# A change to a kernel

A Trainium2 kernel in raw Bass. Each change is traced through the code before it is run; then its result is given, and at the end why.

## The inputs

From the reference program:

~~~python
D_MODEL = 1024
BATCH = 1
SEQ = 256
DEPTH = 2
GRID_W = 64
CTX_LEN = 256
HEAD_DIM = 64
ROPE_THETA = 10000.0
NORM_EPS = 1e-6
NEG_INF = -1e30
A_HEADS = 4
A_KV_HEADS = 2
WINDOW = 128
A_BLOCK = 128
SSD_HEADS = 4
SSD_HEAD_DIM = 64
SSD_GROUPS = 2
SSD_STATE = 64
SSD_CHUNK = 128
SSD_CONV = 4
LRU_WIDTH = 256
LRU_BLOCKS = 4
LRU_BLOCK_DIM = LRU_WIDTH // LRU_BLOCKS
LRU_CONV = 4
LRU_C = 8.0
D_HEADS = 4
D_KV_HEADS = 2
Q_BLOCK = 128
N_EXPERTS = 64
N_EXPERT_GROUPS = 8
TOPK_GROUPS = 4
TOP_K = 8
EXPERT_HIDDEN = 256
SHARED_HIDDEN = 256
ROUTED_SCALE = 2.5
MOE_BLOCK = 128
A_Q = A_HEADS * HEAD_DIM
A_KV = A_KV_HEADS * HEAD_DIM
SSD_INNER = SSD_HEADS * SSD_HEAD_DIM
SSD_BC = SSD_GROUPS * SSD_STATE
SSD_CONV_CH = SSD_INNER + 2 * SSD_BC
D_Q = D_HEADS * HEAD_DIM
D_KV = D_KV_HEADS * HEAD_DIM
IN_SPLITS = (A_Q, A_KV, A_KV,
             SSD_INNER, SSD_INNER, SSD_BC, SSD_BC, SSD_HEADS, SSD_HEADS,
             LRU_WIDTH, LRU_WIDTH,
             D_Q, D_KV, D_KV)
~~~

The reference program's inputs, by name, type and shape:

~~~text
x: float32 [1, 256, 1024]
c: float32 [1, 1024]
ctx: float32 [1, 256, 1024]
c_ctx: float32 [1024]
w_ada: float32 [2, 1024, 6144]
b_ada: float32 [2, 6144]
g_mix_pre: float32 [2, 1024]
g_mix_post: float32 [2, 1024]
g_ffn_pre: float32 [2, 1024]
g_ffn_post: float32 [2, 1024]
w_in: float32 [2, 1024, 2312]
w_out: float32 [2, 1024, 1024]
a_sink: float32 [2, 4]
ssd_conv_w: float32 [2, 4, 512]
ssd_conv_b: float32 [2, 512]
ssd_dt_bias: float32 [2, 2, 4]
ssd_a_log: float32 [2, 2, 4]
ssd_d: float32 [2, 4]
ssd_norm: float32 [2, 256]
lru_conv_w: float32 [2, 4, 256]
lru_conv_b: float32 [2, 256]
lru_w_a: float32 [2, 2, 4, 64, 64]
lru_b_a: float32 [2, 2, 256]
lru_w_i: float32 [2, 2, 4, 64, 64]
lru_b_i: float32 [2, 2, 256]
lru_lambda: float32 [2, 2, 256]
d_q_norm: float32 [2, 64]
d_k_norm: float32 [2, 64]
router_w: float32 [2, 1024, 64]
router_bias: float32 [2, 64]
exp_w_gate: float32 [2, 64, 1024, 256]
exp_w_up: float32 [2, 64, 1024, 256]
exp_w_down: float32 [2, 64, 256, 1024]
sh_w_gate: float32 [2, 1024, 256]
sh_w_up: float32 [2, 1024, 256]
sh_w_down: float32 [2, 256, 1024]
~~~

## The kernel

This version passes the check below. Parts that the changes do not touch are left out, as marked.

~~~python
from contextlib import ExitStack
import concourse.bass as bass
from concourse import mybir
F32 = mybir.dt.float32
BF16 = mybir.dt.bfloat16
I32 = mybir.dt.int32
U32 = mybir.dt.uint32
ALU = mybir.AluOpType
ACT = mybir.ActivationFunctionType
AX = mybir.AxisListType.X
P = 128
DM = 1024
SEQ = 256
CTX = 256
T = CTX + SEQ
NT = T // P
# ... lines 17 to 19 left out
NE = 64
TOPK = 8
HID = 256
SLOTS = 64
# ... lines 24 to 28 left out
LRU_C = 8.0
C_A, C_Z, C_XBC, C_DT, C_LRU, C_D = 0, 512, 768, 1280, 1288, 1800
# ... lines 31 to 37 stand in the diff
for _n, _w in CONST:
    COFF[_n] = _o
    _o += _w
CKEEP = COFF["triS"]
def build(nc, I, out):
    ctx = ExitStack()
    with ctx:
        arena = ctx.enter_context(nc.sbuf_tensor("arena", [P, 53200], F32))
# ... lines 46 to 51 left out
        def at(off, *shape):
            n = 1
            for s in shape:
                n *= s
            v = arena[:, off:off + n]
            if len(shape) == 1:
                return v
            names = "abcd"[:len(shape)]
            return v.rearrange("p (" + " ".join(names) + ") -> p " + " ".join(names),
                               **{k: s for k, s in zip(names[1:], shape[1:])})
        def at16(off, *shape):
            n = 1
            for s in shape:
                n *= s
            v = arena[:, off:off + (n + 1) // 2].bitcast(BF16)
            if len(shape) == 1:
                return v
            names = "abcd"[:len(shape)]
            return v.rearrange("p (" + " ".join(names) + ") -> p " + " ".join(names),
                               **{k: s for k, s in zip(names[1:], shape[1:])})
# ... lines 72 to 76 left out
        rPROJ = region(9284)
        rXC = region(2048)
        rXT = region(1536)
        rC = region(CKEEP)
# ... lines 81 to 83 left out
        rMisc = region(300)
        X = at(rX, NT, DM)
        H = at(rH, NT, DM)
# ... lines 87 to 89 left out
        ring = [rRING + 6144 * k for k in range(3)]
# ... lines 91 to 117 left out
        PTB = [at(rPROJ + 5152 + 1536 + 512 * k, 512) for k in range(2)]
        JUNK = at(rXC, DM)
        OTMP = [at(rXC + 1024 + 512 * k, 512) for k in range(2)]
        IDENT = at(rC + COFF["ident"], P)
        TRIU = at(rC + COFF["triU"], P)
        TRIL = at(rC + COFF["triL"], P)
        IOTA = at(rC + COFF["iota"], P)
# ... lines 125 to 130 stand in the diff
        SSDN = at(o, 256); o += 256
        GQK = at(o, 6, HD); o += 384
        RW = at(o, 8, NE); o += 512
        RB = at(o, NE); o += 64
# ... lines 135 to 162 left out
        MX = at(o + 236, 3, 4)
        CT2 = CT
# ... lines 165 to 170 stand in the diff
        SEL = at(o, NT, NE); o += 256
        TOP = at(o, NT, NG, 8); o += 256
        MR = at(o, NT, NE); o += 256
        CI = at(o, NT, NE); o += 256
        GG = at(o, NT, NE); o += 256
        KV = at16(o, NT, NE, 3); o += 384
# ... lines 177 to 181 left out
        CNT = at(o, NE); o += 64
        NB = at(o, NE); o += 64
        PEND = at(o, NE); o += 64
        PST = at(o, NE); o += 64
        LE = at(o, NE); o += 64
# ... lines 187 to 213 stand in the diff
        SGT = at(rMOD + 1536, T)
        assert o <= rXT + 1536
        KV_DVE = 4
        DG = at(rHT, NT, TOPK - KV_DVE, P)
        YK = [at(rRING + 8192 * k, TOPK, DM) for k in range(2)]
# ... lines 219 to 225 stand in the diff
            s = ctx.enter_context(nc.semaphore(name))
            sems.append(s)
            return s
        sp_land = [sem(f"sp_land{k}") for k in range(3)]
# ... lines 230 to 246 left out
        pool_hr = sem("pool_hr")
        pool_g = [sem("pool_g0"), sem("pool_g1")]
        pool_s = [sem("pool_s0"), sem("pool_s1")]
        pool_go = sem("pool_go")
# ... lines 251 to 273 left out
        pe_rk = sem("pe_rk")
        pe_row = sem("pe_row")
# ... lines 276 to 282 stand in the diff
        pe_pv = sem("pe_pv")
        a_ss = sem("a_ss")
# ... lines 285 to 303 left out
        a_pt = sem("a_pt")
        a_so = sem("a_so")
# ... lines 306 to 312 stand in the diff
        a_fs = sem("a_fs")
        v_q = sem("v_q")
        v_ada = sem("v_ada")
        v_m64 = sem("v_m64")
# ... lines 317 to 322 stand in the diff
        v_u = sem("v_u")
        v_ld = sem("v_ld")
# ... lines 325 to 343 left out
        v_sel = sem("v_sel")
        v_eb = sem("v_eb")
# ... lines 346 to 351 stand in the diff
        v_yk = sem("v_yk")
        v_dg = sem("v_dg")
# ... lines 354 to 373 left out
        with nc.Block() as block:
            @block.sync
            def _(sp):
                for t in range(2):
                    sp.dma_start(X[:, t, :], I["ctx"][0, t * P:(t + 1) * P, :]).then_inc(sp_land[0], 16)
                    sp.dma_start(X[:, 2 + t, :], I["x"][0, t * P:(t + 1) * P, :]).then_inc(sp_land[0], 16)
                sp.dma_start(at(rC, CKEEP), I["consts"][:, 0:CKEEP]).then_inc(sp_land[1], 16)
                sp.dma_start(CRAW, I["consts"][:, CKEEP:CW].rearrange("p (a b) -> p a b", a=3)).then_inc(sp_land[1], 16)
                sp.dma_start(HC[:, 0, :], I["c_ctx"].rearrange("(p c) -> p c", c=8)).then_inc(sp_land[2], 16)
                sp.dma_start(HC[:, 1, :], I["c"][0].rearrange("(p c) -> p c", c=8)).then_inc(sp_land[2], 16)
                sp.wait_ge(sp_land[0], 64)
            @block.scalar
            def _(act):
                act.wait_ge(sp_land[2], 32)
                act.activation(SILC, HC.rearrange("p s c -> p c s"), ACT.Silu).then_inc(a_z, 1)
                act.wait_ge(a_z, 1)
            @block.vector
            def _(dve):
                dve.wait_ge(sp_land[1], 32)
                dve.tensor_copy(IDB, IDENT).then_inc(v_q, 1)
# ... lines 394 to 411 left out
        for l in range(DEPTH):
          last = l == DEPTH - 1
          TS = (2, 3) if last else (0, 1, 2, 3)
          NTS = len(TS)
          T0 = TS[0]
# ... lines 417 to 424 left out
          with nc.Block() as block:
            @block.sync
            def _(sp):
# ... lines 428 to 430 left out
                for n in range(N_STATIC):
# ... lines 432 to 434 left out
                    if n < P_PROJ:
                        sp.dma_start(at(ring[k], 8, 512), w_ada[:, :, n * 512:(n + 1) * 512]).then_inc(sp_land[k], 16)
                    elif n == P_PROJ:
                        sp.dma_start(at(ring[k], 8, 264)[:, :, 0:256], w_in[:, :, C_Z:C_Z + 256]).then_inc(sp_land[k], 16)
                        sp.dma_start(at(ring[k], 8, 264)[:, :, 256:264], w_in[:, :, C_DT:C_DT + 8]).then_inc(sp_land[k], 16)
                    elif n < P_ADA2:
                        c0 = (C_LRU, C_XBC, C_A, C_D)[n - P_PROJ - 1]
                        sp.dma_start(at(ring[k], 8, 512), w_in[:, :, c0:c0 + 512]).then_inc(sp_land[k], 16)
                    elif n < P_OUT:
                        w, c0 = ada2_width[n - P_ADA2], 2 * DM + 768 * (n - P_ADA2)
                        sp.dma_start(at(ring[k], 8, w), w_ada[:, :, c0:c0 + w]).then_inc(sp_land[k], 16)
                    elif n < P_SH:
                        sp.dma_start(at(ring[k], 8, 512), w_out[:, :, (n - P_OUT) * 512:(n - P_OUT + 1) * 512]).then_inc(sp_land[k], 16)
                    else:
                        w = at(ring[k], 2, 8, HID)
                        sp.dma_start(w[:, 0], lay("sh_w_gate", l).rearrange("(p c) n -> p c n", c=8)).then_inc(sp_land[k], 16)
                        sp.dma_start(w[:, 1], lay("sh_w_up", l).rearrange("(p c) n -> p c n", c=8)).then_inc(sp_land[k], 16)
                        sp.dma_start(at(ring[k] + 4096, 2, DM), lay("sh_w_down", l).rearrange("(c p) n -> p c n", c=2)).then_inc(sp_land[k], 16)
                eg = I["exp_w_gate"].rearrange("l e k n -> (l e) k n")
# ... lines 454 to 467 stand in the diff
                    sp.sem_inc(sp_go, 1)
                    sp.wait_ge(pe_gu, used + 1)
                    sp.sem_inc(sp_go, 1)
                    load_up(i * 3 + (3 + u), u)
                    sp.wait_ge(pe_dn, used + 1)
                    sp.sem_inc(sp_go, 1)
# ... lines 474 to 483 left out
                for k in range(3):
                    sp.wait_ge(sp_land[k], base_land[k] + 48 * ((NE - 1 - k) // 3 + 1))
                pairs = sp.value_load(NPR[0:1, 0:1], min_val=1, max_val=MAXB // 2 + 1)
                for u in range(2):
                    sp.wait_ge(pool_s[u], pairs * 16 + 16)
                sp.wait_ge(pe_dn, pairs * 2 + 1)
                sp.sem_inc(sp_go, 1)
                sp.wait_ge(pe_gu, pairs * 2 + 2)
# ... lines 492 to 497 left out
            def _(pool):
# ... lines 499 to 505 left out
                if last:
                    pool.memset(QKV["D"][:, 0:T0, 0:256], 0.0).then_inc(pool_dq, 1)
# ... lines 508 to 544 left out
                for j in range(4):
                    rows = RAD2[32 * j:32 * j + 2]
                    pool.dma_start(raw[j], rows[:, 0:960].rearrange("s (n w) -> s n w", n=5)).then_inc(pool_raw, 16)
                    pool.dma_start(raw_end[j], rows[:, 960:1024]).then_inc(pool_raw, 16)
# ... lines 549 to 555 left out
                pool.wait_ge(v_yn, NTS)
# ... lines 557 to 559 left out
                pool.wait_ge(v_x, NTS)
                pool.dma_start(MOD[:, 2, S0:], row_bcast(fin[3][S0:])).then_inc(pool_gate2, 16)
# ... lines 562 to 590 stand in the diff
                        pool.indirect_dma_start(out=yrows, out_offset=bass.IndirectOffsetOnAxis(ap=SIXS[u], axis=0),
# ... lines 592 to 599 stand in the diff
                pool.dma_reset(all_sems)
            @block.scalar
            def _(act):
                EPSC = COLS[:, 4:5]
                def out_of_transposes(base, tiles):
                    for j in range(2 * len(tiles)):
                        act.wait_ge(pe_tr, base + j + 1)
                        t, hh = tiles[j // 2], j % 2
                        act.activation(HT[:, 4 * hh:4 * hh + 4, tile_of(t)],
                                       bank[j % 2 if base else 6 + j % 2][:, :].rearrange("p (c n) -> p c n", c=4), ACT.Copy).then_inc(a_tr, 1)
                for t in range(NT):
                    act.activation(H[:, t, :], X[:, t, :], ACT.Square, accum_out=SS[:, t:t + 1]).then_inc(a_ss, 1)
                act.wait_ge(a_ss, 4)
                act.activation(SSTD, SS, ACT.Sqrt, bias=EPSC, scale=1.0 / DM).then_inc(a_ss, 1)
                r = 0
                for name, rows, pat in (("lru_conv_w", 8, "j (k p) -> (j k) p"), ("lru_conv_b", 2, "(k p) -> k p"),
# ... lines 616 to 619 left out
                    act.dma_start(PR[r:r + rows, :], lay(name, l).rearrange(pat, p=P)[0:rows]).then_inc(act_pr, 16)
# ... lines 621 to 629 left out
                for d in range(2):
                    for gi, name in enumerate(("lru_w_a", "lru_w_i")):
                        src = lay(name, l)[d].rearrange("(k two) i j -> two i k j", two=2)
                        for half in range(2):
                            dst = BD[64 * half:64 * half + 64, 4 * d + 2 * gi:4 * d + 2 * gi + 2, 64 * half:64 * half + 64]
                            act.dma_start(dst, src[half]).then_inc(act_par, 16)
                            n += 1
                for dst, src in ((DTB, lay("ssd_dt_bias", l).rearrange("d h -> (d h)")),
# ... lines 638 to 640 left out
                    act.dma_start(dst, row_bcast(src)).then_inc(act_par, 16)
# ... lines 642 to 734 left out
                for j in range(6):
                    act.wait_ge(pe_qk, j + 1)
                    q0 = 0 if j % 3 == 2 else K0
                    act.activation(QT["AD"[j // 3]][:, j % 3, q0:], bank[4 + j % 4][:, q0:], ACT.Copy).then_inc(a_qk, 1)
                for u in range(NU + 2):
# ... lines 740 to 750 left out
                    if u >= 2:
# ... lines 752 to 756 left out
                        act.activation(PTB[w % 2][:, 0:nk], bank[2 + w % 2][:, 0:nk], ACT.Copy).then_inc(a_pt, 1)
                for i, t in enumerate(TS):
# ... lines 759 to 764 left out
                    act.activation(SSTD[:, t:t + 1], SSO[:, t:t + 1], ACT.Sqrt, bias=EPSC, scale=1.0 / DM).then_inc(a_so, 1)
                    act.wait_ge(v_x, i + 1)
                    act.activation(H[:, t, :], X[:, t, :], ACT.Square, accum_out=SS[:, t:t + 1]).then_inc(a_ss, 1)
                    act.wait_ge(a_ss, 6 + 2 * i)
                    act.activation(SSTD[:, t:t + 1], SS[:, t:t + 1], ACT.Sqrt, bias=EPSC, scale=1.0 / DM).then_inc(a_ss, 1)
                out_of_transposes(8, TS)
                act.wait_ge(pe_rt, 1)
                act.activation(SGT[0:64, K0:], bank[0][0:64, K0:], ACT.Sigmoid).then_inc(a_rt, 1)
                for k in range(2):
                    act.wait_ge(pe_sh, 2 * k + 1)
# ... lines 775 to 804 stand in the diff
                for i, t in enumerate(TS):
# ... lines 806 to 808 left out
                    act.activation(H[:, 0, :], YS[:, t, :], ACT.Square, accum_out=SS[:, t:t + 1]).then_inc(a_fs, 1)
                act.wait_ge(a_fs, NTS)
                act.activation(SSTD[:, T0:], SS[:, T0:], ACT.Sqrt, bias=EPSC, scale=1.0 / DM).then_inc(a_fs, 1)
            @block.tensor
            def _(pe):
                def transposes(base, tiles):
                    for j in range(2 * len(tiles)):
                        t, hh = tiles[j // 2], j % 2
                        pe.wait_ge(v_h, base // 2 + j // 2 + 1)
                        if base + j >= 2:
                            pe.wait_ge(a_tr, base + j - 1)
                        for q in range(4):
                            c = 4 * hh + q
                            src = H[:, t, c:DM:8] if base else H[:, t, c * P:(c + 1) * P]
# ... lines 823 to 843 left out
                pe.transpose(bank[5][:, 0:66], PR[0:66, :], IDENT[0:66, 0:66]).then_inc(pe_pc, 1)
# ... lines 845 to 1015 left out
                def shared_down(j):
                    t, hf = TS[j // 2], j % 2
                    if j >= 2:
                        pe.wait_ge(a_sd, j - 1)
                    for k in range(2):
                        ins = pe.matmul(bank[2 + hf][:, :], SHT[:, k, tile_of(t)], wd[:, k, hf * 512:(hf + 1) * 512], start=(k == 0), stop=(k == 1))
                    ins.then_inc(pe_sd, 1)
# ... lines 1023 to 1041 left out
                pe.transpose(bank[0][0:1, 0:P], EB[:, 0:1], IDENT).then_inc(pe_row, 1)
                pe.sem_inc(pe_gu, 1)
                pe.sem_inc(pe_dn, 1)
                for j in range(NTS - 1, NTS + 1):
                    shared_down(j)
                pe.wait_ge(v_tab, 1)
# ... lines 1048 to 1074 stand in the diff
                    pe.wait_ge(sp_land[k], e * 16 + (base_land[k] + 48 - 16 * k))
                def down(b_par, k):
                    wv = at(ring[k] + 4096, 2, DM)
                    for c in range(2):
                        for cg in range(2):
                            ins = pe.matmul(bank[2 + b_par][64 * cg:64 * cg + 64, :], HIDT[b_par][:, c, :], wv[:, c, cg * 512:(cg + 1) * 512],
# ... lines 1081 to 1098 stand in the diff
                        up(0, k, range(8), True)
# ... lines 1100 to 1110 stand in the diff
                            pe.wait_ge(v_hid, b + 1)
                            up(1 - u, k, range(5, 6), False)
# ... lines 1113 to 1116 left out
                        with pe.Else():
                            with pe.If(slot == 1):
# ... lines 1119 to 1125 stand in the diff
                        pe.wait_ge(a_y, b + 1)
                        with pe.If(slot_now == 0):
# ... lines 1128 to 1134 left out
                pe.wait_ge(v_hid, pairs * 2 + 1)
                pe.sem_inc(pe_go, 1)
                pe.wait_ge(a_y, pairs * 2 + 2)
                pe.sem_inc(pe_go, 1)
# ... lines 1139 to 1148 left out
            def _(dve):
# ... lines 1150 to 1156 left out
                for t in range(NT):
                    dve.tensor_scalar(H[:, t, :], X[:, t, :], RSTD[:, t:t + 1], None, ALU.mult).then_inc(v_h, 1)
# ... lines 1159 to 1285 left out
                for i, t in enumerate(TS):
# ... lines 1287 to 1300 left out
                    ds = slice(dirs[0], dirs[-1] + 1)
# ... lines 1302 to 1365 left out
                for i, t in enumerate(TS):
# ... lines 1367 to 1371 left out
                    for hf in range(2):
# ... lines 1373 to 1375 left out
                        ins = dve.tensor_tensor(X[:, t, c], X[:, t, c], OTMP[hf], ALU.add)
                    ins.then_inc(v_x, 1)
                    dve.wait_ge(a_ss, 7 + 2 * i)
                    link(dve.reciprocal(RSTD[:, t:t + 1], SSTD[:, t:t + 1]))
                    dve.wait_ge(pool_mod2, 32)
# ... lines 1381 to 1386 stand in the diff
                dve.memset(BASE, 0.0).then_inc(v_pcl, 1)
                dve.memset(TAB, NE - 1).then_inc(v_pcl, 1)
                dve.wait_ge(v_pcl, 6)
                link(dve.tensor_scalar(KV[:, :, :, 0], KV[:, :, :, 0], COLS[:, 0:1], None, ALU.add))
                for t in range(NT):
                    link(dve.memset(KV[:, t, :, 1], float(P * t)))
                dve.wait_ge(pe_rtt, 1)
                sc, bi, sel, gr, ci, gg = (v[:, T0:] for v in (SC, BI, SEL, GR, CI, GG))
                dve.tensor_copy(sc, bank[1][:, 64 * T0:256].rearrange("p (t e) -> p t e", t=NTS)).then_inc(v_sc, 1)
# ... lines 1396 to 1419 left out
                dve.tensor_copy(SELB[:, T0:], sel).then_inc(v_sel, 1)
# ... lines 1421 to 1439 left out
                dve.tensor_scalar(EB[:, 0:1], EB[:, 1:2], float(NE - 1), None, ALU.min).then_inc(v_eb, 1)
# ... lines 1441 to 1445 left out
                link(dve.tensor_scalar(NBH[0:1, :], PEND[0:1, NE - 1:NE], 0.5, 0.25, ALU.mult, ALU.add))
                link(dve.tensor_copy(NPR, NBH[0:1, :]))
                dve.wait_ge(pe_row, 1)
                dve.tensor_copy(TAB[0:1, 0:P], bank[0][0:1, 0:P]).then_inc(v_tab, 1)
# ... lines 1450 to 1481 stand in the diff
                link(dve.tensor_scalar(wsum, wsum, ROUTED_SCALE, None, ALU.mult))
                link(dve.tensor_tensor(sc, sc, wsum.unsqueeze(2).broadcast_to([P, NTS, NE]), ALU.mult))
                for t in TS:
                    for k in range(TOPK):
                        link(dve.scalar_tensor_tensor(out=LE, in0=CI[:, t, :], scalar=float(k + 1), in1=SC[:, t, :],
                                                      op0=ALU.is_equal, op1=ALU.mult, accum_out=WK[:, t, k:k + 1]))
                for t in TS:
# ... lines 1489 to 1518 stand in the diff
                        dve.wait_ge(a_sd, 2 * NTS)
# ... lines 1520 to 1528 left out
                dve.wait_ge(a_fs, NTS + 1)
                link(dve.reciprocal(RSTD[:, T0:], SSTD[:, T0:]))
                dve.wait_ge(pool_gate2, 16)
                for t in TS:
                    link(dve.scalar_tensor_tensor(out=YS[:, t, :], in0=YS[:, t, :], scalar=RSTD[:, t:t + 1], in1=MOD[:, 2, t // 2, :],
                                                  op0=ALU.mult, op1=ALU.mult))
                    dve.tensor_tensor(X[:, t, :], X[:, t, :], YS[:, t, :], ALU.add).then_inc(v_end, 1)
                dve.wait_ge(v_end, NTS)
          nc.all_engine_barrier(sems_to_clear=all_sems)
        with nc.Block() as block:
            @block.sync
            def _(sp):
                for t in range(2):
                    sp.dma_start(out[0, t * P:(t + 1) * P, :], X[:, 2 + t, :]).then_inc(sp_land[0], 16)
                sp.wait_ge(sp_land[0], 32)
def host_constants():
    import numpy as np
    p = np.arange(P)[:, None]
    f = np.arange(P)[None, :]
    c = np.zeros((P, CW), np.float32)
    def put(name, v):
        c[:, COFF[name]:COFF[name] + v.shape[1]] = v
# ... lines 1551 to 1557 stand in the diff
    pos = np.arange(SEQ)
    inv = np.float32(10000.0) ** (-np.arange(0, HD // 2, 2, dtype=np.float32) / np.float32(HD // 2))
    ang = np.concatenate([(pos // 64).astype(np.float32)[:, None] * inv, (pos % 64).astype(np.float32)[:, None] * inv], axis=-1)
    for name, v in (("cos", np.cos(ang)), ("sin", np.sin(ang))):
        put(name, v.astype(np.float32).reshape(2, P, 32).transpose(1, 0, 2).reshape(P, 64))
    cols = np.zeros((P, 16), np.float32)
    pp = np.arange(P)
    cols[:, 0] = pp + 1
    cols[:, 1] = pp
# ... lines 1567 to 1572 stand in the diff
PARAMS = 16 * (8 + 6 + 6 + 1)
# ... lines 1574 to 1590 left out
~~~

## The check

Each version is built for the chip and then run in the instruction-level simulator with its race detector on. The run must end, and the outputs must be finite and agree with the reference within bounds. A version can fail by a data race, a semaphore race, a deadlock, NaN or inf, wrong values, a read of memory that it has not written, or a refusal by the build. The simulator fills memory that was never written with NaN and refuses most reads of bytes that still belong to an earlier tile. The race detector takes semaphore waits and drains, with what follows from them, as order. Queue order serves between TensorE's matmuls and transposes, except in the row-tile case below; on another engine it does not order a compute instruction's write after an earlier compute instruction's read, whatever the distance. It also counts as data races, when nothing orders them, two engines on one PSUM bank and 32-partition quadrant, reads included; two matmuls from different row tiles of one tiling mode into one bank and quadrant; and two Pool instructions in which different Q7 cores both read or both write the same 16 partitions, the cores being counted from each operand's start partition. A wait on an engine's compute instruction covers its earlier compute instructions. Most reads of SBUF or PSUM bytes last written under another tensor's name are refused, padding included.

## Change 1, to the kernel above

~~~diff
--- before.py
+++ after.py
@@ -31,7 +31,7 @@
 MAXB = (T * TOPK + NE * (SLOTS - 1)) // SLOTS
 TABN = 144
 CONST = [("ident", 128), ("triU", 128), ("triL", 128), ("iota", 128), ("cos", 64), ("sin", 64),
-         ("cols", 16), ("triS", 128), ("negL", 128), ("negU", 128)]
+         ("cols", 16), ("dup4", 128), ("dup2", 128), ("triS", 128), ("negL", 128), ("negU", 128)]
 CW = sum(w for _, w in CONST)
 COFF = {}
 _o = 0
@@ -125,6 +125,8 @@
         COS = at(rC + COFF["cos"], 2, 32)
         SIN = at(rC + COFF["sin"], 2, 32)
         COLS = at(rC + COFF["cols"], 16)
+        DUP4 = at(rC + COFF["dup4"], P)
+        DUP2 = at(rC + COFF["dup2"], P)
         CRAW = at(rH, 3, P)
         IDB, NEGL, NEGU, TRISB, ONESB = (at16(rB16 + 64 * k, P) for k in range(5))
         o = rPar
@@ -165,6 +167,7 @@
         HC = at(rMisc + 256, 2, 8)
         SILC = at(rMisc + 272, 8, 2)
         YS = at(rPROJ, NT, DM)
+        HP = at(rPROJ, NT, DM)
         o = rPROJ + 4096
         SC = at(o, NT, NE); o += 256
         BI = at(o, NT, NE); o += 256
@@ -187,27 +190,29 @@
         RROW = at(o, P); o += 128
         WSUM = at(o, NT); o += 4
         EB = at(o, 4); o += 4
-        OH = [at16(o + 256 * k, NT, P) for k in range(2)]; o += 512
+        OH = at16(o, NT, P); o += 256
         XG = [at(o + 512 * k, 512) for k in range(2)]; o += 1024
-        HS = at(o, 256); o += 256
+        HS = at(o, P); o += P
+        HIDB = at(o, P); o += P
         assert o <= rPROJ + 9284, o - rPROJ
-        HIDB = at(rMisc, 256)
         o = rXC
-        XGT = [at(o + 512 * k, 4, 2, SLOTS) for k in range(2)]; o += 1024
+        XGT = [at(o + 512 * k, 8, SLOTS) for k in range(2)]; o += 1024
         YSB = [at(o + 512 * k, 512) for k in range(2)]; o += 1024
         o = rXT
         HIDT = [at(o + 128 * k, 2, SLOTS) for k in range(2)]; o += 256
         SIXT = arena[:, o:o + TABN].bitcast(U32); o += TABN
         SIXS = [arena[:, o + k:o + k + 1].bitcast(U32) for k in range(2)]; o += 2
-        GIX = [arena[:, o + k:o + k + 1].bitcast(U32) for k in range(2)]; o += 2
+        GIX = arena[:, o:o + 4].bitcast(U32); o += 4
         TAB = arena[0:1, o:o + TABN].bitcast(I32); o += TABN
         TABP = arena[0:1, o:o + NE].bitcast(I32); o += NE
         NPR = arena[0:1, o:o + 1].bitcast(I32); o += 1
         NBH = at(o, 1); o += 1
-        RR = at(o, 4); o += 4
+        RR = at(o, NT, 2); o += 8
         BASE = at(o, 1); o += 1
         M3 = at(o, 4); o += 4
         TK = at(o, 4); o += 4
+        VX = at(o, 8); o += 8
+        KVP = at16(o, NT, 6); o += 12
         ONES64 = at(o, NE); o += 64
         SHT = at(rMOD, 2, T)
         SHS = at(rMOD + 1024, T)
@@ -219,7 +224,7 @@
         bank = [ctx.enter_context(nc.psum_tensor(f"bank{k}", [P, 512], F32)) for k in range(8)]
         mod_raw = nc.dram_tensor("mod_raw", (2, 4 * DM), F32, kind="Internal").ap()
         mod_fin = nc.dram_tensor("mod_fin", (64, P), F32, kind="Internal").ap()
-        hrows = nc.dram_tensor("hrows", (2 * (T + 1), 512), F32, kind="Internal").ap()
+        hrows = nc.dram_tensor("hrows", (4 * (T + 1), 256), F32, kind="Internal").ap()
         yrows = nc.dram_tensor("yrows", (2 * (TOPK * T + 1), 512), F32, kind="Internal").ap()
         sems = []
         def sem(name):
@@ -276,7 +281,7 @@
         pe_meta = sem("pe_meta")
         pe_gu = sem("pe_gu")
         pe_dn = sem("pe_dn")
-        pe_x = sem("pe_x")
+        pe_sp = sem("pe_sp")
         pe_h = sem("pe_h")
         pe_go = sem("pe_go")
         pe_yk = sem("pe_yk")
@@ -306,7 +311,6 @@
         a_rt = sem("a_rt")
         a_sh = sem("a_sh")
         a_sd = sem("a_sd")
-        a_xe = sem("a_xe")
         a_si = sem("a_si")
         a_h = sem("a_h")
         a_y = sem("a_y")
@@ -317,6 +321,7 @@
         v_pc = sem("v_pc")
         v_pcl = sem("v_pcl")
         v_h = sem("v_h")
+        v_hp = sem("v_hp")
         v_hm = sem("v_hm")
         v_v36 = sem("v_v36")
         v_c8 = sem("v_c8")
@@ -346,6 +351,8 @@
         v_tab = sem("v_tab")
         v_oh = sem("v_oh")
         v_ix = sem("v_ix")
+        v_vx = sem("v_vx")
+        v_xt = sem("v_xt")
         v_hid = sem("v_hid")
         v_six = sem("v_six")
         v_ml = sem("v_ml")
@@ -454,14 +461,13 @@
                 eu = I["exp_w_up"].rearrange("l e k n -> (l e) k n")
                 ed = I["exp_w_down"].rearrange("l e k n -> (l e) k n")
                 def load_up(e, k):
-                    w = at(ring[k], 2, 2, 4, HID)
+                    w = at(ring[k], 2, 8 * HID)
                     for j, src in enumerate((eg, eu)):
-                        sp.dma_start(w[:, j].rearrange("p h c n -> p h (c n)"),
-                                     src[bass.ds(l * NE + e, 1)].rearrange("a (h p c) n -> p (a h) (c n)", h=2, c=4)
+                        sp.dma_start(w[:, j], src[bass.ds(l * NE + e, 1)].rearrange("a (p c) n -> p (a c n)", c=8)
                                      ).then_inc(sp_land[k], 16)
                 def load_down(e, k):
-                    sp.dma_start(at(ring[k] + 4096, 2 * DM),
-                                 ed[bass.ds(l * NE + e, 1)].rearrange("a (p c) n -> p (a c n)", c=2)).then_inc(sp_land[k], 16)
+                    sp.dma_start(at(ring[k] + 4096, 2, DM),
+                                 ed[bass.ds(l * NE + e, 1)].rearrange("a (c p) n -> p (a c) n", c=2)).then_inc(sp_land[k], 16)
                 def reload(i, u):
                     used = sp.value_load(TABP[0:1, bass.ds(i * 3 + u, 1)], min_val=0, max_val=MAXB)
                     sp.wait_ge(sp_land[u], i * 48 + (base_land[u] + 48))
@@ -562,29 +568,33 @@
                 for k in range(2):
                     pool.memset(XG[k], 0.0).then_inc(pool_clr, 1)
                 pool.wait_ge(pool_clr, 9)
-                hdst = hrows[2:2 * (T + 1), :].rearrange("(t p h) n -> t p (h n)", t=NT, h=2)
+                hdst = hrows[4:4 * (T + 1), :].rearrange("(t p h) n -> t p (h n)", t=NT, h=4)
                 for i, t in enumerate(TS):
-                    pool.wait_ge(v_h, NT + i + 1)
-                    pool.dma_start(hdst[t], H[:, t, :]).then_inc(pool_hr, 16)
+                    pool.wait_ge(v_hp, i + 1)
+                    pool.dma_start(hdst[t], HP[:, t, :]).then_inc(pool_hr, 16)
                 pool.wait_ge(pool_hr, 16 * NTS)
                 for k in range(2):
-                    pool.dma_start(hrows[k:k + 1, :], X[0:1, 0, 0:512]).then_inc(pool_s[k], 16)
+                    pool.dma_start(hrows[k:k + 1, :], X[0:1, 0, 0:256]).then_inc(pool_s[k], 16)
                 def gather(k):
-                    pool.indirect_dma_start(out=XG[k], out_offset=None, in_=hrows,
-                                            in_offset=bass.IndirectOffsetOnAxis(ap=GIX[k], axis=0),
-                                            bounds_check=2 * (T + 1) - 1, oob_is_err=False).then_inc(pool_g[k], 16)
-                for b in range(3):
-                    pool.wait_ge(v_ix, b + 1)
-                    if b >= 2:
-                        pool.wait_ge(pe_x, b - 1)
-                    gather(b % 2)
+                    for h in range(2):
+                        pool.indirect_dma_start(out=XG[k][:, 256 * h:256 * h + 256], out_offset=None, in_=hrows,
+                                                in_offset=bass.IndirectOffsetOnAxis(ap=GIX[:, 2 * k + h:2 * k + h + 1], axis=0),
+                                                bounds_check=4 * (T + 1) - 1, oob_is_err=False).then_inc(pool_g[k], 16)
+                for j in range(2):
+                    pool.wait_ge(v_ix, j + 1)
+                    for k in range(2):
+                        if j:
+                            pool.wait_ge(v_xt, k + 1)
+                        gather(k)
                 pairs = pool.value_load(NPR[0:1, 0:1], min_val=1, max_val=MAXB // 2 + 1)
                 with pool.Fori(0, pairs) as i:
                     for u in range(2):
-                        pool.wait_ge(v_ix, i * 2 + (u + 4))
-                        pool.wait_ge(pe_x, i * 2 + (u + 2))
+                        if u == 0:
+                            pool.wait_ge(v_ix, i + 3)
+                            pool.sem_inc(pool_go, 1)
+                        pool.wait_ge(v_xt, i * 2 + (u + 3))
                         pool.sem_inc(pool_go, 1)
-                        gather((u + 1) % 2)
+                        gather(u)
                         pool.wait_ge(v_six, i * 2 + (u + 1))
                         pool.wait_ge(a_y, i * 2 + (u + 3))
                         pool.sem_inc(pool_go, 1)
@@ -592,8 +602,8 @@
                                                 in_=YSB[u], in_offset=None,
                                                 bounds_check=2 * (TOPK * T + 1) - 1, oob_is_err=False
                                                 ).then_inc(pool_s[u], 16)
-                pool.wait_ge(pool_g[0], pairs * 16 + 32)
-                pool.wait_ge(pool_g[1], pairs * 16 + 16)
+                for u in range(2):
+                    pool.wait_ge(pool_g[u], pairs * 32 + 64)
                 for u in range(2):
                     pool.wait_ge(pool_s[u], pairs * 16 + 16)
                 pool.sem_inc(pool_go, 1)
@@ -775,30 +785,25 @@
                     if k:
                         act.wait_ge(v_shm, k)
                     act.activation(SHS[:, K0:], bank[2 + 2 * k][:, K0:], ACT.Silu).then_inc(a_sh, 1)
+                act.wait_ge(pool_hr, 16 * NTS)
                 for j in range(2 * NTS):
                     act.wait_ge(pe_sd, j + 1)
                     act.activation(YS[:, TS[j // 2], (j % 2) * 512:(j % 2 + 1) * 512], bank[2 + j % 2][:, :], ACT.Copy).then_inc(a_sd, 1)
                 act.sem_inc(a_y, 2)
-                def xe(b_par, val):
-                    act.wait_ge(pe_x, val)
-                    act.activation(XGT[b_par], bank[(4, 6)[b_par]][:, :].rearrange("p (c h s) -> p c h s", c=4, h=2), ACT.Copy).then_inc(a_xe, 1)
                 def silu(b_par, val, free):
                     act.wait_ge(pe_gu, val + 1)
                     if free is not None:
                         act.wait_ge(v_hid, free)
-                    act.activation(HS[64:128, :], bank[b_par][0:64, 0:HID], ACT.Silu).then_inc(a_si, 1)
+                    act.activation(HS, bank[b_par][:, 0:P], ACT.Silu).then_inc(a_si, 1)
                 act.wait_ge(v_tab, 1)
                 pairs = act.value_load(NPR[0:1, 0:1], min_val=1, max_val=MAXB // 2 + 1)
-                xe(0, 1)
-                xe(1, 2)
                 silu(0, 1, None)
                 act.preload_act_table(ACT.Silu)
                 with act.Fori(0, pairs) as i:
                     for u in range(2):
                         act.wait_ge(pe_h, i * 2 + (u + 1))
-                        act.activation(HIDT[u], bank[5][:, 0:2 * SLOTS].rearrange("p (c s) -> p c s", c=2), ACT.Copy).then_inc(a_h, 1)
+                        act.activation(HIDT[u], bank[5][:, 0:P].rearrange("p (c s) -> p c s", c=2), ACT.Copy).then_inc(a_h, 1)
                         silu(1 - u, i * 2 + (u + 2), i * 2 + (u + 1))
-                        xe(u, i * 2 + (u + 3))
                         act.wait_ge(pe_dn, i * 2 + (u + 2))
                         act.wait_ge(pool_s[u], i * 16 + 16)
                         act.activation(YSB[u], bank[2 + u][:, :], ACT.Copy).then_inc(a_y, 1)
@@ -1048,27 +1053,25 @@
                 pairs = pe.value_load(NPR[0:1, 0:1], min_val=1, max_val=MAXB // 2 + 1)
                 def expert_of(b):
                     return pe.value_load(TAB[0:1, bass.ds(b, 1)], min_val=0, max_val=NE - 1)
-                def meta(b_par, b, val_oh, val_ix):
-                    e = expert_of(b)
+                def meta(val_oh, val_vx):
                     pe.wait_ge(v_oh, val_oh)
+                    if val_vx is not None:
+                        pe.wait_ge(v_vx, val_vx)
+                    for t in TS:
+                        ins = pe.matmul(bank[7][:, 0:6], OH[:, t, :], KVP[:, t, :], start=(t == T0), stop=(t == NT - 1))
+                    ins.then_inc(pe_meta, 1)
+                def spread(val_vx, val_ix):
+                    pe.wait_ge(v_vx, val_vx)
                     if val_ix is not None:
                         pe.wait_ge(v_ix, val_ix)
-                    for t in TS:
-                        ins = pe.matmul(bank[7][:, 0:3], OH[b_par][:, t, :], KV[:, t, bass.ds(e, 1), :].rearrange("p a c -> p (a c)"),
-                                        start=(t == T0), stop=(t == NT - 1))
-                    ins.then_inc(pe_meta, 1)
-                def turn_tokens(b_par, val):
-                    pe.wait_ge(pool_g[b_par], val)
-                    for c in range(4):
-                        ins = pe.transpose(bank[(4, 6)[b_par]][:, c * P:(c + 1) * P], XG[b_par][:, c:512:4], IDENT)
-                    ins.then_inc(pe_x, 1)
+                    pe.matmul(bank[7][:, 8:12], DUP4, VX[:, 0:4], start=True, stop=True)
+                    pe.matmul(bank[7][:, 12:14], DUP2, VX[:, 4:6], start=True, stop=True).then_inc(pe_sp, 1)
                 def up(b_par, k, chunks, last):
-                    wv = at(ring[k], 2, 2, 4, HID)
-                    for c8 in chunks:
-                        hh, c = c8 // 4, c8 % 4
-                        for gu in range(2):
-                            ins = pe.matmul(bank[b_par][64 * gu:64 * gu + 64, 0:HID], XGT[b_par][:, c, hh, :], wv[:, gu, hh, c, :],
-                                            start=(c8 == 0), stop=(c8 == 7))
+                    wv = at(ring[k], 2, 8, HID)
+                    for c in chunks:
+                        for nh in range(2):
+                            ins = pe.matmul(bank[b_par][64 * nh:64 * nh + 64, 0:HID].rearrange("p (g n) -> p g n", g=2), XGT[b_par][:, c, :],
+                                            wv[:, :, c, P * nh:P * nh + P], start=(c == 0), stop=(c == 7))
                     if last:
                         ins.then_inc(pe_gu, 1)
                 def expert_landed(e, k):
@@ -1081,18 +1084,15 @@
                                             start=(c == 0), stop=(c == 1))
                     ins.then_inc(pe_dn, 1)
                 def turn_hidden():
-                    for c in range(2):
-                        ins = pe.transpose(bank[5][:, c * SLOTS:(c + 1) * SLOTS], HIDB[64:128, c:HID:2], IDENT[64:128, 64:128])
-                    ins.then_inc(pe_h, 1)
-                meta(0, 0, 1, None)
-                meta(1, 1, 2, 1)
-                for j in range(NTS + 1, 2 * NTS):
-                    shared_down(j)
-                turn_tokens(0, 16)
-                meta(0, 2, 3, 2)
-                turn_tokens(1, 16)
+                    pe.transpose(bank[5][:, 0:P], HIDB, IDENT).then_inc(pe_h, 1)
+                for j in range(3):
+                    meta(j + 1, j if j else None)
+                    spread(j + 1, j if j else None)
+                    if j == 0:
+                        for q in range(NTS + 1, 2 * NTS):
+                            shared_down(q)
                 e = expert_of(0)
-                pe.wait_ge(a_xe, 1)
+                pe.wait_ge(v_xt, 1)
                 for k in range(3):
                     with pe.If(e % 3 == k):
                         expert_landed(e, k)
@@ -1100,11 +1100,14 @@
                 with pe.Fori(0, pairs) as i:
                     for u in range(2):
                         b = i * 2 + u
-                        meta(1 - u, b + 3, b + 4, b + 3)
+                        if u == 0:
+                            meta(i + 4, i + 3)
+                        else:
+                            spread(i + 4, i + 3)
                         slot_now = None if u == 0 else slot
                         e = expert_of(b + 1)
                         slot = pe.snap(e % 3)
-                        pe.wait_ge(a_xe, b + 2)
+                        pe.wait_ge(v_xt, b + 2)
                         def up_and_turn(k):
                             expert_landed(e, k)
                             up(1 - u, k, range(0, 5), False)
@@ -1119,7 +1122,6 @@
                                 up_and_turn(1)
                             with pe.Else():
                                 up_and_turn(2)
-                        turn_tokens(u, i * 16 + 32)
                         if u == 0:
                             slot_now = pe.snap(expert_of(b) % 3)
                         pe.wait_ge(a_h, b + 1)
@@ -1381,6 +1383,9 @@
                     link(dve.scalar_tensor_tensor(out=H[:, t, :], in0=X[:, t, :], scalar=RSTD[:, t:t + 1], in1=MOD[:, 0, t // 2, :],
                                                   op0=ALU.mult, op1=ALU.mult))
                     dve.tensor_tensor(H[:, t, :], H[:, t, :], MOD[:, 1, t // 2, :], ALU.add).then_inc(v_h, 1)
+                    dve.wait_ge(v_h, NT + i + 1)
+                    dve.tensor_copy(HP[:, t, :].rearrange("p (q c d) -> p q d c", q=4, c=8),
+                                    H[:, t, :].rearrange("p (q d c) -> p q d c", q=4, c=8)).then_inc(v_hp, 1)
                 dve.memset(GS12, 1.0e30).then_inc(v_pcl, 1)
                 dve.memset(ONES64, 1.0).then_inc(v_pcl, 1)
                 dve.memset(KV[:, :, :, 0], 0.0).then_inc(v_pcl, 1)
@@ -1450,32 +1455,75 @@
                 dve.wait_ge(v_tab, 1)
                 def expert_of(b):
                     return dve.value_load(TAB[0:1, bass.ds(b, 1)], min_val=0, max_val=NE - 1)
-                def one_hot(par, b, chain):
-                    e = expert_of(b)
-                    if not (isinstance(b, int) and b == 0):
-                        dve.wait_ge(v_oh, b)
-                    chain(dve.tensor_scalar(RR[:, T0:].unsqueeze(2), GG[:, T0:, bass.ds(e, 1)], BASE[:, 0:1], None, ALU.subtract))
-                    chain(dve.tensor_scalar(BASE, BASE, float(SLOTS), None, ALU.add))
-                    dve.tensor_tensor(OH[par][:, T0:], IOTA.unsqueeze(1).broadcast_to([P, NTS, P]),
-                                      RR[:, T0:].unsqueeze(2).broadcast_to([P, NTS, P]), ALU.is_equal).then_inc(v_oh, 1)
-                def rows(par, b, six, chain):
-                    if not (isinstance(b, int) and b == 0):
-                        dve.wait_ge(v_ix, b)
-                    chain(dve.tensor_copy(M3[:, 0:3], bank[7][:, 0:3]))
+                def one_hot(b, val, chain):
+                    es = [expert_of(b + k) for k in range(2)]
+                    if val is not None:
+                        dve.wait_ge(pe_meta, val)
+                    for k in range(2):
+                        chain(dve.tensor_scalar(RR[:, T0:, k:k + 1], GG[:, T0:, bass.ds(es[k], 1)], BASE[:, 0:1], None, ALU.subtract))
+                        chain(dve.tensor_copy(KVP[:, T0:, 3 * k:3 * k + 3], KV[:, T0:, bass.ds(es[k], 1), :].rearrange("p t a c -> p t (a c)")))
+                    chain(dve.tensor_scalar(BASE, BASE, float(P), None, ALU.add))
+                    return dve.tensor_tensor(OH[:, T0:].rearrange("p t (k s) -> p t k s", k=2),
+                                             IOTA.rearrange("p (k s) -> p k s", k=2).unsqueeze(1).broadcast_to([P, NTS, 2, SLOTS]),
+                                             RR[:, T0:].unsqueeze(3).broadcast_to([P, NTS, 2, SLOTS]), ALU.is_equal).then_inc(v_oh, 1)
+                def slots(val, val_sp, chain):
+                    dve.wait_ge(pe_meta, val)
+                    if val_sp is not None:
+                        dve.wait_ge(pe_sp, val_sp)
+                    for k in range(2):
+                        chain(dve.tensor_copy(M3[64 * k:64 * k + 64, 0:3], bank[7][64 * k:64 * k + 64, 3 * k:3 * k + 3]))
                     chain(dve.tensor_scalar(TK[:, 0:1], M3[:, 0:1], 0.0, BIG_ROW, ALU.is_equal, ALU.mult))
                     chain(dve.scalar_tensor_tensor(out=TK[:, 1:2], in0=M3[:, 0:1], scalar=M3[:, 1:2], in1=TK[:, 0:1], op0=ALU.add, op1=ALU.add))
-                    chain(dve.tensor_scalar(GIX[par], TK[:, 1:2], 2.0, COLS[:, 2:3], ALU.mult, ALU.add))
                     chain(dve.tensor_tensor(TK[:, 2:3], TK[:, 1:2], M3[:, 2:3], ALU.add))
-                    dve.tensor_scalar(six, TK[:, 2:3], 2.0, COLS[:, 2:3], ALU.mult, ALU.add).then_inc(v_ix, 1)
-                one_hot(0, 0, link)
-                one_hot(1, 1, link)
-                for b in range(3):
-                    dve.wait_ge(pe_meta, b + 1)
-                    if b == 2:
-                        dve.wait_ge(pool_g[0], 16)
-                    rows(b % 2, b, SIXT[:, b:b + 1], link)
-                    if b < 2:
-                        one_hot(b % 2, b + 2, link)
+                    chain(dve.tensor_scalar(VX[:, 0:4], COLS[:, 10:14], TK[:, 1:2], None, ALU.mult))
+                    dve.tensor_scalar(VX[:, 4:6], COLS[:, 14:16], TK[:, 2:3], None, ALU.mult).then_inc(v_vx, 1)
+                def indices(six, val, chain):
+                    dve.wait_ge(pe_sp, val)
+                    chain(dve.tensor_scalar(six, bank[7][:, 12:14], COLS[:, 2:3], None, ALU.add))
+                    dve.tensor_scalar(GIX, bank[7][:, 8:12], COLS[:, 5:6], None, ALU.add).then_inc(v_ix, 1)
+                def turn_tokens(k, val):
+                    dve.wait_ge(pool_g[k], val)
+                    dve.transpose(XGT[k].rearrange("p c (h s) -> p h c s", h=2),
+                                  XG[k].rearrange("p (h c d) -> p h c d", h=2, c=8)).then_inc(v_xt, 1)
+                one_hot(0, None, link)
+                slots(1, None, link)
+                one_hot(2, 1, link)
+                indices(SIXT[:, 0:2], 1, link)
+                slots(2, 1, link)
+                one_hot(4, 2, link)
+                for k in range(2):
+                    turn_tokens(k, 32)
+                indices(SIXT[:, 2:4], 2, link)
+                slots(3, 2, link)
+                one_hot(6, 3, link)
+                def product(par, val, hfree):
+                    dve.wait_ge(a_si, val)
+                    if hfree is not None:
+                        dve.wait_ge(pe_h, hfree)
+                    dve.tensor_tensor(HIDB, HS, bank[par][:, P:2 * P], ALU.mult).then_inc(v_hid, 1)
+                product(0, 1, None)
+                pairs = dve.value_load(NPR[0:1, 0:1], min_val=1, max_val=MAXB // 2 + 1)
+                PER = 12
+                with dve.Fori(0, pairs) as i:
+                    n = [0]
+                    def chain(ins):
+                        n[0] += 1
+                        ins.then_inc(v_ml, 1)
+                        dve.wait_ge(v_ml, i * PER + n[0])
+                    for u in range(2):
+                        b = i * 2 + u
+                        dve.wait_ge(pe_gu, b + 2)
+                        turn_tokens(u, i * 32 + 64)
+                        product(1 - u, b + 2, b + 1)
+                        if u == 0:
+                            dve.wait_ge(pool_g[1], i * 32 + 64)
+                            indices(SIXT[:, bass.ds(i * 2 + 4, 2)], i + 3, chain)
+                            slots(i + 4, i + 3, chain)
+                        else:
+                            one_hot(b + 7, i + 4, chain)
+                        dve.wait_ge(pool_s[u], i * 16 + 16)
+                        dve.tensor_copy(SIXS[u], SIXT[:, bass.ds(b, 1)]).then_inc(v_six, 1)
+                    assert n[0] == PER, n[0]
                 wsum = WSUM[:, T0:]
                 link(dve.tensor_reduce(wsum, sc, AX, ALU.add))
                 link(dve.reciprocal(wsum, wsum))
@@ -1489,30 +1537,6 @@
                     for k in range(KV_DVE, TOPK):
                         ins = dve.tensor_scalar(DG[:, t, k - KV_DVE, :], IDENT, WK[:, t, k:k + 1], None, ALU.mult)
                 ins.then_inc(v_dg, 1)
-                def product(par, val, hfree):
-                    dve.wait_ge(a_si, val)
-                    if hfree is not None:
-                        dve.wait_ge(pe_h, hfree)
-                    dve.tensor_tensor(HIDB[64:128, :], HS[64:128, :], bank[par][64:128, 0:HID], ALU.mult).then_inc(v_hid, 1)
-                product(0, 1, None)
-                pairs = dve.value_load(NPR[0:1, 0:1], min_val=1, max_val=MAXB // 2 + 1)
-                PER = 7
-                with dve.Fori(0, pairs) as i:
-                    for u in range(2):
-                        b = i * 2 + u
-                        n = [0]
-                        def chain(ins):
-                            n[0] += 1
-                            ins.then_inc(v_ml, 1)
-                            dve.wait_ge(v_ml, b * PER + n[0])
-                        dve.wait_ge(pe_meta, b + 4)
-                        dve.wait_ge(pool_g[1 - u], i * 16 + 16 * (1 + u))
-                        rows(1 - u, b + 3, SIXT[:, bass.ds(b + 3, 1)], chain)
-                        one_hot(u, b + 4, chain)
-                        product(1 - u, b + 2, b + 1)
-                        dve.wait_ge(pool_s[u], i * 16 + 16)
-                        dve.tensor_copy(SIXS[u], SIXT[:, bass.ds(b, 1)]).then_inc(v_six, 1)
-                        assert n[0] == PER, n[0]
                 for i, t in enumerate(TS):
                     dve.wait_ge(sp_yk[i % 2], 16 * (i // 2 + 1))
                     if i == 0:
@@ -1551,7 +1575,9 @@
     put("ident", (p == f).astype(np.float32))
     put("triU", (p <= f).astype(np.float32))
     put("triL", (p >= f).astype(np.float32))
-    put("iota", np.broadcast_to(f % SLOTS, (P, P)).astype(np.float32))
+    put("iota", np.broadcast_to(f, (P, P)).astype(np.float32))
+    put("dup4", (p % 32 == f % 32).astype(np.float32))
+    put("dup2", (p % 64 == f % 64).astype(np.float32))
     put("triS", (p < f).astype(np.float32))
     put("negL", np.where(p > f, np.float32(NEG), np.float32(0)))
     put("negU", np.where(f > p, np.float32(NEG), np.float32(0)))
@@ -1567,6 +1593,11 @@
     cols[:, 2] = pp >= 64
     cols[:, 3] = 1.0
     cols[:, 4] = EPS
+    cols[:, 5] = pp // 32
+    for k in range(4):
+        cols[:, 10 + k] = 4.0 * (pp // 32 == k)
+    for k in range(2):
+        cols[:, 14 + k] = 2.0 * (pp // 64 == k)
     cols[:, 9] = (pp % 32) // 8 == 2
     put("cols", cols)
     return c
~~~

### Trace

1. The hunks in order.
 - Constants dup4 and dup2 are inserted before triS. CKEEP grows by 256 words, and DUP4 and DUP2 are views in rC.
 - HP overlays YS at rPROJ. OH becomes one buffer, and HIDB moves from rMisc to rPROJ. XGT becomes (8, 64), GIX has 4 columns, RR is (NT, 2), and VX and KVP are new.
 - hrows becomes 4*(T+1) rows of 256.
 - Semaphores: pe_x and a_xe go; pe_sp, v_hp, v_vx and v_xt come.
 - SP: new layouts for the up and down weights.
 - Pool: HP is stored, and each gather is two DMAs of 256 columns.
 - ACT: waits pool_hr before writing YS, drops xe, and silu uses 128 partitions.
 - PE: meta handles a pair (bank 7, columns 0:6), spread writes bank 7 columns 8:14, turn_tokens is removed, and up, turn_hidden and the prologue are rewritten.
 - DVE: HP copy, one_hot, slots, indices, turn_tokens, and the loop with PER = 12.
 - Host: iota is f, dup4 and dup2 are put, and cols 5 and 10..15 are filled.

2. Space. `CRAW` loads `CKEEP:CW` as a=3. triS, negL and negU remain the last 384 columns, so it fits. The rPROJ tail was 512+1024+256 = 1792 words and is now 256+1024+128+128 = 1536. The rXT items sum to about 720 of 1536 words. The rC region grows by 256 words; some of the other regions of the 53200-word arena are left out, so no total can be formed.

3. Token layout. Is HP the order that the weights want? `(q d c) -> q d c` puts H[256q+8d+c] at HP[256q+32c+d]. Row 4·token+q is gathered into partition 32q+s for slot 32h+s. The 32x32 block transpose gives XGT[32q+d, c, 32h+s], which is feature 8(32q+d)+c. Weights laid `(p c)` hold row 8p+c at partition p, chunk c. They agree.

4. Indices. VX column k holds 4·TK where p//32 == k. DUP4 copies it to every m with m%32 == p%32, then `COLS[:, 5:6]` adds m//32. Columns 0 and 1 serve block 0, columns 2 and 3 block 1; `gather(k)` uses 2k+h. DUP2 with cols 14 and 15 gives 2·row plus (m>=64). These values are right.

5. Pair one-hot. IOTA now runs 0..127 and BASE steps by 128, so column 64k+s picks GG-BASE = 64k+s with expert es[k]. KVP columns 3k..3k+2 carry that expert. Slots copies partitions 64k.. from columns 3k.., which is right. The largest TAB read is at i=63: b+7 = 134, then 135, below 144. SIXT reaches 132. Other users of IOTA are not printed.

6. Hidden path. Bank rows 64nh+slot hold gate n in columns 0:128 and up in 128:256. HIDB transposed gives [n, 64nh+slot], meaning hidden unit 128nh+n. The down weights `(c p)` match. HS and HIDB are fully written before they are read. HS reuse waits v_hid, and HIDB reuse waits pe_h.

7. Gather counts. Each gather adds 32. The prologue gathers twice per parity, so pool_g[k] reaches 64. The loop adds 32 per trip: i=0 waits for 64, i=1 for 96, and the last Pool wait is pairs*32+64. Second gathers wait v_xt 1 and 2, trip 0 waits 3 and 4, and trip i waits 2i+3 and 2i+4. GIX is rewritten only after both parities' counts: `turn_tokens(k, 32)` for the second write, pool_g[0] and pool_g[1] at 64 for the third. XGT reuse waits pe_gu b+2, which covers up(b). These waits make progress in both orders of the loop.

8. YS over HP. ACT's `act.wait_ge(pool_hr, 16 * NTS)` follows the stores, so YS does not overwrite rows in flight. Earlier readers of rPROJ words 0..4095 stand in omitted lines.

9. Bank 7 in the loop. PE writes columns 0:6 and 8:14; DVE reads both in the same bank and all quadrants. Can meta(i+4) meet indices(i+3)? At i=0, DVE runs `product(1 - u, b + 2, b + 1)` first and waits a_si 2. That silu waits pe_gu 3, posted by the up of u=0, after meta(4) on PE. So meta(4) precedes indices(3). The next meta(5) waits v_oh 5, which follows indices(3) in DVE's stream. In slots, pe_sp i+3 is already met before reading, and spread(i+4) waits v_vx i+4. The loop is ordered.

10. Bank 7 in the prologue. DVE runs: one_hot(0) → v_oh 1; slots(1) → v_vx 1; one_hot(2,1) → v_oh 2; indices(1) waits pe_sp 1, reads bank 7 columns 12:14 and 8:12, → v_ix 1; slots(2,1) waits pe_meta 2 and pe_sp 1. PE runs: meta(1); spread(1), waiting v_vx 1, → pe_sp 1; three shared_down; meta(2), called as `meta(j + 1, j if j else None)` with j=1, so it waits v_oh 2 and v_vx 1 only. Both are posted before indices(1). The wait on v_ix 1 belongs to spread(2), after meta(2).

11. Does anything else put indices(1) before meta(2)? The shared_down calls between them wait on a_sd, which ACT posts from pe_sd after pool_hr. None of those follows v_ix 1. The reverse order is absent too: indices(1) waits only pe_sp 1, posted before meta(2), and the wait pe_meta 2 comes later, in slots(2). So TensorE's write of bank 7 columns 0:6 and VectorE's read of columns 8:14 are unordered. The removed meta waited `v_ix`, which covered DVE's bank reads; the new one does not.

12. The columns differ, but as the Trainium skill's PSUM page states, two engines on one bank and quadrant collide whatever the addresses, and guarding must be by bank. The three shared_down matmul pairs may separate them in time, which is not an order.

13. The next pair is the same. indices(2) follows one_hot(4,2) (v_oh 3) and two turn_tokens, whose pool_g waits depend on v_ix 1. meta(3) waits v_oh 3 and v_vx 2, both earlier than indices(2). indices(2) waits pe_sp 2, not pe_meta 3. Here no shared_down stands between spread(2) and meta(3), although the DVE transposes may delay the read past meta(3).

14. Ranking. Values, counts and shapes hold on the printed lines. The unordered pair on bank 7, meta(2) against indices(1), is met first, in layer 0. It is missing from the wait graph on every schedule, so the race detector should report it. The remaining uncertainty is arena space and omitted users. The forecast is a PSUM bank race.

Verdict before the run: it fails with a data race (chance of passing: 10 in 100).

### Result

The version failed with a data race.

~~~text
PsumBankConflict: PSUM bank conflict (core 0): PE WRITE(bank7) and the earlier DVE READ(bank7) both use PSUM bank 7, partitions 0-31, and nothing orders them: the earlier instruction is DVE instruction #525 and engine PE is only synchronized with DVE instructions through #523.
Prior Instruction I-3976 : DVE TensorScalarPtr wait:S[v_q]>=242 out=[dt.uint32@arena_set+48598:[[53200, 128], [1, 4]]] in=[dt.float32@bank7_set+8:[[512, 128], [1, 4]], dt.float32@arena_set+50377:[[53200, 128], [1, 1]]] op0=AluOpType.add reverse0=False op1=AluOpType.bypass reverse1=False apply_transpose=False is_tensor_scalar_addr=False is_scalar_tensor_tensor=False is_tensor_tensor_scan=False negate_second_output=False  update:S[v_ix]++1
Current Instruction I-2481 :  PE Matmult wait:S[v_vx]>=1 out=[dt.float32@bank7_set:[[512, 128], [1, 6]]] in=[dt.bfloat16@arena_set+97674:[[106400, 128], [1, 6]], dt.bfloat16@arena_set+87760:[[106400, 128], [1, 128]]] start_tensor_calc=True stop_tensor_calc=False tile_size=(128, 128) tile_position=(0, 0) 
~~~

## Trying a fix

Steps 10 and 11 found this. DVE #525, I-3976, is `indices(1)` reading bank 7 columns 8:12 for v_ix; I-2481 is `meta(2)`, whose v_vx wait reaches only #523. A v_ix wait before prologue `meta` orders this pair and step 13's; in the loop it would deadlock.

~~~diff
--- before.py
+++ after.py
@@ -1087,4 +1087,6 @@
                     pe.transpose(bank[5][:, 0:P], HIDB, IDENT).then_inc(pe_h, 1)
                 for j in range(3):
+                    if j:
+                        pe.wait_ge(v_ix, j)
                     meta(j + 1, j if j else None)
                     spread(j + 1, j if j else None)
~~~

Before meta(2) and meta(3), v_ix 1 and 2 now cover both bank reads of the preceding `indices`. VectorE reaches them without the later pe_meta count: indices(1) needs only pe_sp 1, indices(2) needs pe_sp 2 and gathers already released by v_ix 1. No cycle appears, and no space or count changes. In the loop, pe_gu and a_si keep meta before indices. The risk left is a second fault in the loop or in omitted users of the changed regions. Chance of passing: 70 in 100.

The patched version passed the check.

The run confirms that the two prologue waits cure the reported race and the pair of step 13 in the simulator; the patched version was not run on a chip. They give up the overlap of the second and third `meta` with the preceding index reads. "whose v_vx wait reaches only #523" is wrong: v_vx 1 ends at `slots(1, None, link)`; the v_oh 2 wait reaches further, to the one-hot just before the two `indices` instructions. Neither wait was tested alone.

## Why change 1 failed

The deciding rule, in the check's text and the Trainium skill's PSUM page, is bank and quadrant, not column. Before the change, `meta(1, 1, 2, 1)` and `meta(0, 2, 3, 2)` carried v_ix counts, which covered VectorE's earlier bank 7 reads. On a chip, overlap in time raises `PSUM_COLLISION` and readers mostly get wrong data; whether these two instructions overlap was not run.

The trace in hindsight. Steps 10 and 11 decided it.

One small slip in step 5: "SIXT reaches 132"; at i=63 the two-column slice starts at 130, so the last column is 131, with 132 its exclusive end.

The pair in step 13, meta(3) against indices(2), had the same missing order. It was not run separately; the patched version orders it by the wait on v_ix 2.

Step 9 holds: the patched version left the loop's use of bank 7 as it was and passed.

Steps 2, 5 and 8 rested in part on left-out lines; the pass of the patched version settles the arena space, the other users of `IOTA` and the overlay for the simulator. The trace never asked about hrows rows 2 and 3. The patched version still leaves them unwritten on the printed lines, and its pass shows no failure from that in this check.

To carry over. When new matmul outputs join a PSUM bank that another engine uses, check every access by one engine against every access by the other in the same bank and 32-partition quadrant, whatever the columns, and see whether a wait moved to a later helper still covers the earlier one.
